# A change to a kernel

A Trainium2 kernel in Tile for eight cores. Each change is traced through the code before it is run; then its result is given, and at the end why.

## The reference

~~~python
import math
import jax, jax.numpy as jnp
from jax import lax
import numpy as np
D_MODEL = 1024
BATCH = 1
SEQ = 512
DEPTH = 2
CHUNK = 64
Q_BLOCK = 128
N_MIXERS = 2
ATTN_HEADS = 8
ATTN_HEAD_DIM = 64
ATTN_WIDTH = ATTN_HEADS * 2 * ATTN_HEAD_DIM
ROPE_DIM = ATTN_HEAD_DIM // 4
ROPE_THETA = 500000.0
CONV_WIDTH = 3
CONV_CH = D_MODEL
D_FF = -(-8 * D_MODEL // (3 * 256)) * 256
ALPHA = (2 * DEPTH) ** 0.25
BETA = (8 * DEPTH) ** -0.25
N_ATTN_LAYERS = (DEPTH + 1) // 2
N_CONV_LAYERS = DEPTH // 2
LN_EPS = 1e-5
NEG_INF = -1e30
kernel_name = "hybrid_diffattn_shortconv_deepnorm"
def layer_norm(x, g, b):
    xf = x.astype(jnp.float32)
    mu = jnp.mean(xf, axis=-1, keepdims=True)
    xc = xf - mu
    var = jnp.mean(xc * xc, axis=-1, keepdims=True)
    y = xc * lax.rsqrt(var + LN_EPS) * g.astype(jnp.float32) + b.astype(jnp.float32)
    return y.astype(x.dtype)
def rms_norm(x, g):
    xf = x.astype(jnp.float32)
    y = xf * lax.rsqrt(jnp.mean(xf * xf, axis=-1, keepdims=True) + LN_EPS) * g.astype(jnp.float32)
    return y.astype(x.dtype)
def rope_tables(seq):
    pos = jnp.arange(seq, dtype=jnp.float32)
    inv = ROPE_THETA ** (-jnp.arange(0, ROPE_DIM, 2, dtype=jnp.float32) / ROPE_DIM)
    ang = pos[:, None] * inv[None, :]
    return jnp.cos(ang), jnp.sin(ang)
def partial_rotary(x, cos, sin):
    half = ROPE_DIM // 2
    c = cos[None, :, None, None, :].astype(x.dtype)
    s = sin[None, :, None, None, :].astype(x.dtype)
    x1 = x[..., :half]
    x2 = x[..., half:ROPE_DIM]
    rot = jnp.concatenate([x1 * c - x2 * s, x2 * c + x1 * s], axis=-1)
    return jnp.concatenate([rot, x[..., ROPE_DIM:]], axis=-1)
def lambda_init_fn(layer_idx):
    return 0.8 - 0.6 * math.exp(-0.3 * layer_idx)
def diff_attention(x, w_qkv, w_o, lq1, lk1, lq2, lk2, g_sub, lam_init):
    B, S, _ = x.shape
    H, Dh = ATTN_HEADS, ATTN_HEAD_DIM
    qkv = jnp.einsum('bsd,de->bse', x, w_qkv)
    q = qkv[..., :ATTN_WIDTH].reshape(B, S, H, 2, Dh)
    k = qkv[..., ATTN_WIDTH:2 * ATTN_WIDTH].reshape(B, S, H, 2, Dh)
    v = qkv[..., 2 * ATTN_WIDTH:].reshape(B, S, H, 2 * Dh)
    cos, sin = rope_tables(S)
    q = partial_rotary(q, cos, sin) * (Dh ** -0.5)
    k = partial_rotary(k, cos, sin)
    f32 = jnp.float32
    lam = (jnp.exp(jnp.sum(lq1.astype(f32) * lk1.astype(f32)))
           - jnp.exp(jnp.sum(lq2.astype(f32) * lk2.astype(f32))) + lam_init)
    nb = S // Q_BLOCK
    q_blocks = jnp.moveaxis(q.reshape(B, nb, Q_BLOCK, H, 2, Dh), 1, 0)
    key_chunk = jnp.arange(S) // CHUNK
    def one_block(args):
        q_blk, bi = args
        s = jnp.einsum('bqhcd,bkhcd->bhcqk', q_blk, k).astype(f32)
        q_chunk = (bi * Q_BLOCK + jnp.arange(Q_BLOCK)) // CHUNK
        mask = key_chunk[None, :] <= q_chunk[:, None]
        s = jnp.where(mask, s, NEG_INF)
        p = jax.nn.softmax(s, axis=-1)
        a = p[:, :, 0] - lam * p[:, :, 1]
        return jnp.einsum('bhqk,bkhe->bqhe', a.astype(v.dtype), v)
    o = lax.map(one_block, (q_blocks, jnp.arange(nb)))
    o = jnp.moveaxis(o, 0, 1).reshape(B, S, H, 2 * Dh)
    o = rms_norm(o, g_sub) * (1.0 - lam_init)
    return jnp.einsum('bse,ed->bsd', o.reshape(B, S, ATTN_WIDTH), w_o)
def short_gated_conv(x, w_in, w_conv, w_out):
    bcx = jnp.einsum('bsd,de->bse', x, w_in)
    b_gate = bcx[..., :CONV_CH]
    c_gate = bcx[..., CONV_CH:2 * CONV_CH]
    xt = bcx[..., 2 * CONV_CH:]
    u = c_gate * xt
    y = lax.conv_general_dilated(
        u, w_conv[:, None, :], window_strides=(1,),
        padding=[(CONV_WIDTH - 1, 0)],
        dimension_numbers=('NWC', 'WIO', 'NWC'),
        feature_group_count=CONV_CH)
    return jnp.einsum('bsc,cd->bsd', b_gate * y, w_out)
def swiglu(x, w_gate, w_up, w_down):
    h = jax.nn.silu(jnp.einsum('bsd,df->bsf', x, w_gate)) * jnp.einsum('bsd,df->bsf', x, w_up)
    return jnp.einsum('bsf,fd->bsd', h, w_down)
def setup_float32(seed: int = 0) -> dict:
    key = jax.random.key(0)
    ks = jax.random.split(key, 18)
    f32 = jnp.float32
    def nrm(k, shape, scale):
        return jax.random.normal(k, shape, f32) * scale
    NA, NC, Dh = N_ATTN_LAYERS, N_CONV_LAYERS, ATTN_HEAD_DIM
    return {
        'x': nrm(ks[0], (BATCH, SEQ, D_MODEL), 1.0),
        'attn_w_qkv': nrm(ks[1], (NA, D_MODEL, 3 * ATTN_WIDTH), D_MODEL ** -0.5),
        'attn_w_o': nrm(ks[2], (NA, ATTN_WIDTH, D_MODEL), ATTN_WIDTH ** -0.5 * BETA),
        'attn_lambda_q1': nrm(ks[3], (NA, Dh), 0.1),
        'attn_lambda_k1': nrm(ks[4], (NA, Dh), 0.1),
        'attn_lambda_q2': nrm(ks[5], (NA, Dh), 0.1),
        'attn_lambda_k2': nrm(ks[6], (NA, Dh), 0.1),
        'attn_subln_g': 1.0 + nrm(ks[7], (NA, 2 * Dh), 0.02),
        'conv_w_in': nrm(ks[8], (NC, D_MODEL, 3 * CONV_CH), D_MODEL ** -0.5),
        'conv_w': nrm(ks[9], (NC, CONV_WIDTH, CONV_CH), CONV_WIDTH ** -0.5),
        'conv_w_out': nrm(ks[10], (NC, CONV_CH, D_MODEL), CONV_CH ** -0.5 * BETA),
        'ffn_w_gate': nrm(ks[11], (DEPTH, D_MODEL, D_FF), D_MODEL ** -0.5),
        'ffn_w_up': nrm(ks[12], (DEPTH, D_MODEL, D_FF), D_MODEL ** -0.5),
        'ffn_w_down': nrm(ks[13], (DEPTH, D_FF, D_MODEL), D_FF ** -0.5 * BETA),
        'ln1_g': 1.0 + nrm(ks[14], (DEPTH, D_MODEL), 0.02),
        'ln1_b': nrm(ks[15], (DEPTH, D_MODEL), 0.02),
        'ln2_g': 1.0 + nrm(ks[16], (DEPTH, D_MODEL), 0.02),
        'ln2_b': nrm(ks[17], (DEPTH, D_MODEL), 0.02),
    }
def reference_float32(x, attn_w_qkv, attn_w_o, attn_lambda_q1, attn_lambda_k1, attn_lambda_q2,
              attn_lambda_k2, attn_subln_g, conv_w_in, conv_w, conv_w_out,
              ffn_w_gate, ffn_w_up, ffn_w_down, ln1_g, ln1_b, ln2_g, ln2_b):
    h = x
    for i in range(DEPTH):
        j = i // N_MIXERS
        if i % N_MIXERS == 0:
            m = diff_attention(h, attn_w_qkv[j], attn_w_o[j], attn_lambda_q1[j],
                               attn_lambda_k1[j], attn_lambda_q2[j], attn_lambda_k2[j],
                               attn_subln_g[j], lambda_init_fn(i))
        else:
            m = short_gated_conv(h, conv_w_in[j], conv_w[j], conv_w_out[j])
        h = layer_norm(ALPHA * h + m, ln1_g[i], ln1_b[i])
        h = layer_norm(ALPHA * h + swiglu(h, ffn_w_gate[i], ffn_w_up[i], ffn_w_down[i]),
                       ln2_g[i], ln2_b[i])
    return h
_drawn_inputs = setup_float32
def setup_float32(seed=0):
    import zlib
    import numpy as np
    out = dict(_drawn_inputs(seed))
    spreads = {}
    factors = {'attn_lambda_q1': 6.489,
     'attn_lambda_k1': 4.713,
     'attn_lambda_q2': 8.0,
     'attn_subln_g': 8.0}
    for name, (base, spread) in spreads.items():
        noise = np.random.default_rng([zlib.crc32(name.encode()), seed]).standard_normal(out[name].shape)
        drawn = base * np.exp(spread * noise) if base else spread * noise
        out[name] = __import__('jax').numpy.asarray(drawn.astype(out[name].dtype))
    for name, factor in factors.items():
        out[name] = (out[name] * factor).astype(out[name].dtype)
    return out
def setup_inputs():
    return {k: jnp.asarray(v).astype(jnp.bfloat16) for k, v in setup_float32(0).items()}
def reference(**inputs):
    out = reference_float32(**{k: v.astype(jnp.float32) for k, v in inputs.items()})
    return jax.tree.map(lambda v: v.astype(jnp.bfloat16), out)
~~~

## The kernel

This version passes the check below.

~~~python
import math
from contextlib import ExitStack
import ml_dtypes
import numpy as np
import concourse.bass as bass
from concourse import mybir
A8 = ("core_a", "core_b", "hbm")
BF = mybir.dt.bfloat16
F32 = mybir.dt.float32
I32 = mybir.dt.int32
ACT = mybir.ActivationFunctionType
ALU = mybir.AluOpType
AX = mybir.AxisListType
ALPHA = 4.0 ** 0.25
EPS = 1e-5
LAM_INIT = 0.2
GROUPS = [list(range(8))]
def input_shard_spec():
    return {
        "attn_w_o": (None, A8, None),
        "conv_w": (None, None, A8),
        "conv_w_out": (None, A8, None),
        "ffn_w_gate": (None, None, A8),
        "ffn_w_up": (None, None, A8),
        "ffn_w_down": (None, A8, None),
    }
def _consts():
    ident = np.eye(128, dtype=np.float32)
    p = np.arange(128)
    avg = ((p[:, None] % 32) == (p[None, :] % 32)).astype(np.float32) * 0.25
    pos = np.arange(512, dtype=np.float32)
    inv = np.float32(500000.0) ** (-np.arange(0, 16, 2, dtype=np.float32) / np.float32(16))
    ang = pos[:, None] * inv[None, :]
    c, s = np.cos(ang), np.sin(ang)
    ct = np.concatenate([c, c], -1).reshape(4, 128, 1, 16)
    st = np.concatenate([-s, s], -1).reshape(4, 128, 1, 16)
    ct = np.broadcast_to(ct, (4, 128, 4, 16)).transpose(1, 0, 2, 3).reshape(128, 256)
    st = np.broadcast_to(st, (4, 128, 4, 16)).transpose(1, 0, 2, 3).reshape(128, 256)
    u = np.zeros((128, 128), np.float32)
    v = np.zeros((128, 128), np.float32)
    for r in (0, 64):
        u[r, :64] = 1.0
        v[r, 64:] = -1e30
    f32c = np.concatenate([ident, avg, ct, st], 1).astype(np.float32)
    bfc = np.concatenate([ident, u, v], 1).astype(ml_dtypes.bfloat16)
    return np.ascontiguousarray(f32c), np.ascontiguousarray(bfc)
def kernel(tc, ins, outs):
    nc = tc.nc
    x = ins["x"]
    out = outs[0]
    f32c, bfc = _consts()
    f32d = nc.inline_tensor(f32c, name="cf32")
    bfd = nc.inline_tensor(bfc, name="cbf16")
    pid = nc.sync.partition_id()
    with ExitStack() as es:
        P1 = es.enter_context(tc.sbuf_pool(name="p1", bufs=1))
        W2 = es.enter_context(tc.sbuf_pool(name="w2", bufs=2))
        W4 = es.enter_context(tc.sbuf_pool(name="w4", bufs=4))
        PB = es.enter_context(tc.tile_pool(name="pb", bufs=4, space=bass.MemoryType.PSUM))
        PM = es.enter_context(tc.tile_pool(name="pm", bufs=2, space=bass.MemoryType.PSUM))
        PS = es.enter_context(tc.tile_pool(name="ps", bufs=2, space=bass.MemoryType.PSUM))
        cb = P1.tile([128, 384], BF, name="cb")
        cf = P1.tile([128, 768], F32, name="cf")
        xt = [P1.tile([128, 1024], BF, name=f"x{i}") for i in range(4)]
        wq = P1.tile([128, 8, 384], BF, name="wq")
        wqv = ins["attn_w_qkv"][0].rearrange("(k p) (j h f) -> p k j h f", p=128, j=3, h=8)
        nc.sync.dma_start(out=xt[0][:], in_=x[0, 0:128, :])
        nc.scalar.dma_start(out=cb[:], in_=bfd[:, :])
        for j in range(3):
            nc.sync.dma_start(out=wq[:, :, j * 128:(j + 1) * 128], in_=wqv[:, :, j, bass.ds(pid, 1), :].rearrange("p k h f -> p k (h f)"))
        nc.scalar.dma_start(out=xt[1][:], in_=x[0, 128:256, :])
        nc.scalar.dma_start(out=cf[:], in_=f32d[:, :])
        for i in (2, 3):
            nc.sync.dma_start(out=xt[i][:], in_=x[0, i * 128:(i + 1) * 128, :])
        idb, um, vm = cb[:, 0:128], cb[:, 128:256], cb[:, 256:384]
        idf, avg = cf[:, 0:128], cf[:, 128:256]
        ctab, stab = cf[:, 256:512], cf[:, 512:768]
        lamv = P1.tile([128, 4, 64], BF, name="lamv")
        for i, n in enumerate(("attn_lambda_q1", "attn_lambda_k1", "attn_lambda_q2", "attn_lambda_k2")):
            nc.scalar.dma_start(out=lamv[:, i, :], in_=ins[n][0:1, :].broadcast_to([128, 64]))
        gsub = P1.tile([128, 1], BF, name="gsub")
        nc.scalar.dma_start(out=gsub[:], in_=ins["attn_subln_g"].rearrange("o e -> e o"))
        wo = P1.tile([128, 1024], BF, name="wo")
        nc.sync.dma_start(out=wo[:], in_=ins["attn_w_o"][0])
        xown = x[0].rearrange("(t s r a) (q c) -> t r q s a c", t=2, s=2, r=8, a=16, q=4)
        res0 = []
        for t in range(2):
            r = P1.tile([128, 256], BF, name=f"res0_{t}")
            for q in range(4):
                for s in range(2):
                    nc.sync.dma_start(
                        out=r[q * 32 + s * 16:q * 32 + s * 16 + 16, :],
                        in_=xown[t, bass.ds(pid, 1), q, s].rearrange("r a c -> (r a) c"),
                    )
            res0.append(r)
        gt, bt = {}, {}
        for nm in ("ln1", "ln2"):
            for l in range(2):
                for kind, d in (("g", gt), ("b", bt)):
                    tl = P1.tile([128, 256], BF, name=f"{nm}{kind}{l}")
                    src = ins[f"{nm}_{kind}"][l].rearrange("(q o c) -> q o c", q=4, o=1)
                    for q in range(4):
                        nc.scalar.dma_start(out=tl[q * 32:(q + 1) * 32, :], in_=src[q].broadcast_to([32, 256]))
                    d[nm, l] = tl
        wg, wu, wd = [], [], []
        def load_ffn(l):
            g = P1.tile([128, 8, 352], BF, name=f"wg{l}")
            u = P1.tile([128, 8, 352], BF, name=f"wu{l}")
            d = P1.tile([128, 3, 1024], BF, name=f"wd{l}")
            for h in range(2):
                nc.sync.dma_start(out=g[:, 4 * h:4 * h + 4], in_=ins["ffn_w_gate"][l].rearrange("(k p) f -> p k f", p=128)[:, 4 * h:4 * h + 4])
                nc.sync.dma_start(out=u[:, 4 * h:4 * h + 4], in_=ins["ffn_w_up"][l].rearrange("(k p) f -> p k f", p=128)[:, 4 * h:4 * h + 4])
            for k in range(2):
                nc.sync.dma_start(out=d[:, k], in_=ins["ffn_w_down"][l, k * 128:(k + 1) * 128, :])
            nc.sync.dma_start(out=d[0:96, 2], in_=ins["ffn_w_down"][l, 256:352, :])
            wg.append(g), wu.append(u), wd.append(d)
        load_ffn(0)
        wi = P1.tile([128, 8, 384], BF, name="wi")
        wiv = ins["conv_w_in"][0].rearrange("(k p) (j h f) -> p k j h f", p=128, j=3, h=8)
        for j in range(3):
            nc.sync.dma_start(out=wi[:, :, j * 128:(j + 1) * 128], in_=wiv[:, :, j, bass.ds(pid, 1), :].rearrange("p k h f -> p k (h f)"))
        wc = P1.tile([128, 3], BF, name="wc")
        nc.sync.dma_start(out=wc[:], in_=ins["conv_w"][0].rearrange("j c -> c j"))
        wco = P1.tile([128, 1024], BF, name="wco")
        nc.sync.dma_start(out=wco[:], in_=ins["conv_w_out"][0])
        load_ffn(1)
        lp = P1.tile([128, 2, 64], F32, name="lp")
        nc.vector.tensor_mul(lp[:], lamv[:, 0::2, :], lamv[:, 1::2, :])
        ls = P1.tile([128, 2], F32, name="ls")
        nc.vector.tensor_reduce(ls[:], lp[:], axis=AX.X, op=ALU.add)
        le = P1.tile([128, 2], F32, name="le")
        nc.scalar.activation(le[:], ls[:], ACT.Exp)
        nlam = P1.tile([128, 1], F32, name="nlam")
        nc.vector.scalar_tensor_tensor(nlam[:], le[:, 1:2], -LAM_INIT, le[:, 0:1], op0=ALU.add, op1=ALU.subtract)
        gs8 = P1.tile([128, 1], F32, name="gs8")
        nc.vector.tensor_scalar_mul(gs8[:], gsub[:], 1.0 - LAM_INIT)
        wcf = P1.tile([128, 3], F32, name="wcf")
        nc.vector.tensor_copy(wcf[:], wc[:])
        ub = P1.tile([128, 514], F32, name="ub")
        nc.gpsimd.memset(ub[:, 0:2], 0.0)
        def rsqrt(y, v, tag):
            hv = W2.tile([128, 1], F32, name=f"rq_h{tag}")
            nc.vector.tensor_scalar_mul(hv[:], v[:], -0.5)
            cur = W2.tile([128, 1], I32, name=f"rq_s{tag}")
            nc.vector.tensor_scalar(cur[:], v[:].bitcast(I32), -0.5, 1597463007.0, ALU.mult, ALU.add)
            cur = cur[:].bitcast(F32)
            for i in range(3):
                a = W2.tile([128, 1], F32, name=f"rq_a{tag}")
                nc.vector.tensor_scalar(a[:], cur, cur, hv[:], ALU.mult, ALU.mult)
                nxt = y if i == 2 else W2.tile([128, 1], F32, name=f"rq_y{tag}")
                nc.vector.tensor_scalar(nxt[:], a[:], 1.5, cur, ALU.add, ALU.mult)
                cur = nxt[:]
        xT0 = P1.tile([128, 8, 512], BF, name="xT0")
        qkT = P1.tile([128, 2, 512], BF, name="qkT")
        qkv = [P1.tile([128, 384], BF, name=f"qkv{i}") for i in range(4)]
        def qkv_tile(ti):
            pt = PM.tile([128, 8, 128], BF, name="pm")
            for k in range(8):
                nc.tensor.transpose(pt[:, k, :], xt[ti][:, k * 128:(k + 1) * 128], idb)
            sl = slice(ti * 128, (ti + 1) * 128)
            nc.vector.tensor_copy(xT0[:, 0:4, sl], pt[:, 0:4, :])
            nc.scalar.copy(xT0[:, 4:8, sl], pt[:, 4:8, :])
            pq = PB.tile([128, 384], F32, name="pb")
            for k in range(8):
                nc.tensor.matmul(pq[:], xT0[:, k, sl], wq[:, k, :], start=(k == 0), stop=(k == 7))
            o = qkv[ti]
            nc.scalar.copy(o[:], pq[:])
            pv = pq[:, 0:256].rearrange("p (g d) -> p g d", g=4)
            cs = ctab[:, ti * 64:(ti + 1) * 64].rearrange("p (g d) -> p g d", g=4)
            sn = stab[:, ti * 64:(ti + 1) * 64].rearrange("p (g d) -> p g d", g=4)
            t1 = W2.tile([128, 4, 16], F32, name="rt1")
            t2 = W2.tile([128, 4, 16], F32, name="rt2")
            nc.vector.tensor_mul(t1[:], pv[:, :, 0:16], cs)
            nc.vector.tensor_mul(t2[:, :, 0:8], pv[:, :, 8:16], sn[:, :, 0:8])
            nc.vector.tensor_mul(t2[:, :, 8:16], pv[:, :, 0:8], sn[:, :, 8:16])
            nc.vector.tensor_add(o[:, 0:256].rearrange("p (g d) -> p g d", g=4)[:, :, 0:16], t1[:], t2[:])
            pk = PS.tile([128, 2, 128], BF, name="ps")
            for j in range(2):
                nc.tensor.transpose(pk[:, j, :], o[:, j * 128:(j + 1) * 128], idb)
            nc.vector.tensor_copy(qkT[:, :, sl], pk[:])
        oT = [P1.tile([128, 256], BF, name=f"oT{t}") for t in range(2)]
        def attn_q(ti):
            n = (ti + 1) * 128
            sl = slice(ti * 128, (ti + 1) * 128)
            mx = W2.tile([128, 2], F32, name="mx")
            ss = W2.tile([128, 2], F32, name="ss")
            sc = []
            for c in range(2):
                cp = slice(c * 64, (c + 1) * 64)
                ps = PB.tile([128, 512], F32, name="pb")
                nc.tensor.matmul(ps[:, n - 128:n], qkT[cp, 0, sl], qkT[cp, 1, n - 128:n], start=True, stop=False)
                nc.tensor.matmul(ps[:, n - 128:n], um[cp, :], vm[cp, :], start=False, stop=True)
                if n > 128:
                    nc.tensor.matmul(ps[:, 0:n - 128], qkT[cp, 0, sl], qkT[cp, 1, 0:n - 128], start=True, stop=True)
                nc.vector.reduce_max(mx[:, c:c + 1], ps[:, 0:n], axis=AX.X)
                sc.append(ps)
            nm = W2.tile([128, 2], F32, name="nm")
            nc.vector.tensor_scalar_mul(nm[:], mx[:], -0.125)
            es_ = []
            for c in range(2):
                e = W2.tile([128, 512], BF, name=f"e{c}")
                nc.scalar.activation(e[:, 0:n], sc[c][:, 0:n], ACT.Exp, bias=nm[:, c:c + 1], scale=0.125, accum_out=ss[:, c:c + 1])
                es_.append(e)
            cc = W2.tile([128, 1], F32, name="ccf")
            nc.vector.reciprocal(cc[:], ss[:, 1:2])
            cf2 = W2.tile([128, 1], F32, name="ccf2")
            nc.vector.tensor_scalar(cf2[:], ss[:, 0:1], cc[:], nlam[:], ALU.mult, ALU.mult)
            a = W2.tile([128, 512], BF, name="am")
            nc.vector.scalar_tensor_tensor(a[:, 0:n], es_[1][:, 0:n], cf2[:], es_[0][:, 0:n], op0=ALU.mult, op1=ALU.add)
            pt = PM.tile([128, 4, 128], BF, name="pm")
            for b in range(ti + 1):
                nc.tensor.transpose(pt[:, b, :], a[:, b * 128:(b + 1) * 128], idb)
            aT = W2.tile([128, 4, 128], BF, name="aT")
            nc.scalar.copy(aT[:, 0:ti + 1, :], pt[:, 0:ti + 1, :])
            po = PS.tile([128, 128], F32, name="ps")
            for b in range(ti + 1):
                nc.tensor.matmul(po[:], aT[:, b, :], qkv[b][:, 256:384], start=(b == 0), stop=(b == ti))
            sq = W2.tile([128, 128], BF, name="sq")
            s2 = W2.tile([128, 1], F32, name="s2")
            nc.scalar.activation(sq[:], po[:], ACT.Square, accum_out=s2[:])
            ev = W2.tile([128, 1], F32, name="ev")
            nc.vector.tensor_scalar(ev[:], ss[:, 0:1], ss[:, 0:1], EPS, ALU.mult, ALU.mult)
            vv = W2.tile([128, 1], F32, name="vv")
            nc.vector.tensor_scalar(vv[:], s2[:], 1.0 / 128, ev[:], ALU.mult, ALU.add)
            rr = W2.tile([128, 1], F32, name="rr")
            rsqrt(rr, vv, 'q')
            on = W2.tile([128, 128], BF, name="on")
            nc.vector.tensor_scalar_mul(on[:], po[:], rr[:])
            pT = PS.tile([128, 128], BF, name="ps")
            nc.tensor.transpose(pT[:], on[:], idb)
            nc.scalar.mul(oT[ti // 2][:, (ti % 2) * 128:(ti % 2) * 128 + 128], pT[:], gs8[:])
        evac_flip = [0]
        def evac(dst, src):
            evac_flip[0] ^= 1
            if evac_flip[0]:
                nc.vector.tensor_copy(dst, src)
            else:
                nc.scalar.copy(dst, src)
        def project(t, lhs, w, nk, kp):
            pb = W2.tile([128, 4, 2, 256], BF, name=f"pbuf{t}")
            for s in range(2):
                for h in range(2):
                    ps = PB.tile([128, 512], F32, name="pb")
                    for k in range(nk):
                        nc.tensor.matmul(ps[:], lhs(k)[0:kp(k), s * 128:(s + 1) * 128], w(k)[0:kp(k), h * 512:(h + 1) * 512], start=(k == 0), stop=(k == nk - 1))
                    evac(pb[:, 2 * h:2 * h + 2, s, :], ps[:].rearrange("p (q c) -> p q c", q=2))
            return pb
        def ar_ln(t, pb, res, key, last=False):
            rc = W2.tile([128, 8, 256], BF, name=f"rc{t}")
            with tc.collective(replica_groups=GROUPS, shared_outs=[rc[:]], sems=1, stream=f"s{t}") as cc:
                inc = cc.remote_dma_broadcast_einops(
                    rc[:], pb[:].rearrange("p q s c -> p (q s) c"), remote_sem=cc.sems[0],
                    rearrange="R (S a) b c -> S (b a) R c", sizes={"a": 16})
                cc.wait_inc(cc.sems[0], inc, acquire=[rc[:]])
            sm = PS.tile([128, 256], F32, name="ps")
            for r in range(8):
                nc.tensor.matmul(sm[:], idb, rc[:, r, :], start=(r == 0), stop=(r == 7))
            xx = W2.tile([128, 256], F32, name=f"xx{t}")
            nc.vector.scalar_tensor_tensor(xx[:], res[:], ALPHA, sm[:], op0=ALU.mult, op1=ALU.add)
            st = W2.tile([128, 6], F32, name=f"st{t}")
            nc.vector.bn_stats(st[:], xx[:])
            mv = W2.tile([128, 2], F32, name=f"mv{t}")
            nc.vector.bn_aggr(mv[:], st[:])
            nc.vector.scalar_tensor_tensor(mv[:, 1:2], mv[:, 0:1], mv[:, 0:1], mv[:, 1:2], op0=ALU.mult, op1=ALU.add)
            pm = PS.tile([128, 2], F32, name="ps")
            nc.tensor.matmul(pm[:], avg, mv[:], start=True, stop=True)
            mm = W2.tile([128, 2], F32, name=f"mm{t}")
            nc.vector.tensor_copy(mm[:], pm[:])
            va = W2.tile([128, 1], F32, name=f"va{t}")
            nc.vector.scalar_tensor_tensor(va[:], mm[:, 0:1], mm[:, 0:1], mm[:, 1:2], op0=ALU.mult, op1=ALU.subtract, reverse1=True)
            rs = W2.tile([128, 1], F32, name=f"rs{t}")
            nc.vector.tensor_scalar_add(va[:], va[:], EPS)
            rsqrt(rs, va, f's{t}')
            tt = W2.tile([128, 256], F32, name=f"tt{t}")
            nc.vector.scalar_tensor_tensor(tt[:], xx[:], mm[:, 0:1], gt[key][:], op0=ALU.subtract, op1=ALU.mult)
            if last:
                h = W2.tile([128, 256], BF, name=f"hl{t}")
            else:
                h = W2.tile([128, 256], F32, name=f"h{t}")
            nc.vector.scalar_tensor_tensor(h[:], tt[:], rs[:], bt[key][:], op0=ALU.mult, op1=ALU.add)
            if last:
                fin = W2.tile([128, 8, 256], BF, name=f"fin{t}")
                with tc.collective(replica_groups=GROUPS, shared_outs=[fin[:]], sems=1, stream=f"s{t}") as cc:
                    inc = cc.remote_dma_broadcast_einops(fin[:], h[:], remote_sem=cc.sems[0], repeat="R p f -> S p R f")
                    cc.wait_inc(cc.sems[0], inc, acquire=[fin[:]])
                ov = out[0].rearrange("(t s r a) (q c) -> t q s a r c", t=2, s=2, r=8, a=16, q=4)
                for q in range(4):
                    for s in range(2):
                        eng = nc.sync if s == 0 else nc.scalar
                        eng.dma_start(out=ov[t, q, s], in_=fin[q * 32 + s * 16:q * 32 + s * 16 + 16, :, :])
                return None, None
            pT = PS.tile([128, 2, 128], F32, name="ps")
            for b in range(2):
                nc.tensor.transpose(pT[:, b, :], h[:, b * 128:(b + 1) * 128], idf)
            xs = W2.tile([128, 4, 2, 32], BF, name=f"xs{t}")
            nc.vector.tensor_copy(xs[:], pT[:].rearrange("p b (q f) -> p q b f", q=4))
            xg = W2.tile([128, 8, 256], BF, name=f"xg{t}")
            with tc.collective(replica_groups=GROUPS, shared_outs=[xg[:]], sems=1, stream=f"s{t}") as cc:
                inc = cc.remote_dma_broadcast_einops(xg[:], xs[:].rearrange("p q b f -> p (q b f)"), remote_sem=cc.sems[0], repeat="R p f -> S p R f")
                cc.wait_inc(cc.sems[0], inc, acquire=[xg[:]])
            xv = xg[:].rearrange("p r (k s a) -> p k s r a", k=8, s=2)
            return h, xv
        def ffn(t, l, xv):
            hT = W2.tile([128, 3, 256], BF, name=f"hT{t}")
            for fb in range(3):
                m = 128 if fb < 2 else 96
                fs = slice(fb * 128, fb * 128 + m)
                pg = PM.tile([128, 2, 256], F32, name="pm")
                for j, w in enumerate((wg[l], wu[l])):
                    for k in range(8):
                        nc.tensor.matmul(pg[0:m, j, :], w[:, k, fs], xv[:, k], start=(k == 0), stop=(k == 7))
                sg = W2.tile([128, 256], F32, name="sg")
                nc.scalar.activation(sg[0:m], pg[0:m, 0, :], ACT.Silu)
                nc.vector.tensor_mul(hT[0:m, fb, :], sg[0:m], pg[0:m, 1, :])
            return project(t, lambda k: hT[:, k, :], lambda k: wd[l][:, k, :], 3, lambda k: 128 if k < 2 else 96)
        def conv(t, xv):
            pc = PM.tile([128, 2, 256], F32, name="pm")
            for j in (1, 2):
                for k in range(8):
                    nc.tensor.matmul(pc[:, j - 1, :], wi[:, k, j * 128:(j + 1) * 128], xv[:, k], start=(k == 0), stop=(k == 7))
            pbt = PM.tile([128, 256], F32, name="pm")
            for k in range(8):
                nc.tensor.matmul(pbt[:], wi[:, k, 0:128], xv[:, k], start=(k == 0), stop=(k == 7))
            cs = W2.tile([128, 256], F32, name="cs")
            nc.scalar.copy(cs[:], pc[:, 0, :])
            o = t * 256
            nc.vector.tensor_mul(ub[:, o + 2:o + 258], cs[:], pc[:, 1, :])
            y = W2.tile([128, 256], F32, name="yc")
            nc.vector.tensor_scalar_mul(y[:], ub[:, o + 2:o + 258], wcf[:, 2:3])
            y1 = W2.tile([128, 256], F32, name="yc1")
            nc.vector.scalar_tensor_tensor(y1[:], ub[:, o + 1:o + 257], wcf[:, 1:2], y[:], op0=ALU.mult, op1=ALU.add)
            y2 = W2.tile([128, 256], F32, name="yc2")
            nc.vector.scalar_tensor_tensor(y2[:], ub[:, o:o + 256], wcf[:, 0:1], y1[:], op0=ALU.mult, op1=ALU.add)
            yb = W2.tile([128, 256], BF, name=f"yb{t}")
            nc.vector.tensor_mul(yb[:], y2[:], pbt[:])
            return project(t, lambda k: yb[:], lambda k: wco[:], 1, lambda k: 128)
        one = lambda k: 128
        pbs = [None, None]
        for t in range(2):
            qkv_tile(2 * t)
            qkv_tile(2 * t + 1)
            attn_q(2 * t)
            attn_q(2 * t + 1)
            pbs[t] = project(t, lambda k, t=t: oT[t][:], lambda k: wo[:], 1, one)
        res = list(res0)
        for stage, key in (("ffn0", ("ln1", 0)), ("conv", ("ln2", 0)), ("ffn1", ("ln1", 1)), ("end", ("ln2", 1))):
            for t in range(2):
                h, xv = ar_ln(t, pbs[t], res[t], key, last=(stage == "end"))
                res[t] = h
                if stage == "conv":
                    pbs[t] = conv(t, xv)
                elif stage != "end":
                    pbs[t] = ffn(t, int(stage[-1]), xv)
~~~

## The check

Each version is built for the chip and then run in the instruction-level simulator with its race detector on. The run must end, and the outputs must be finite and agree with the reference within bounds. A version can fail by a data race, a semaphore race, a deadlock, NaN or inf, wrong values, a read of memory that it has not written, or a refusal by the build. The simulator fills memory that was never written with NaN and refuses most reads of bytes that still belong to an earlier tile. Tile gives a tile its slot at its first write; tiles of one tag take their slots in the order in which the code first writes them, while other ready work may be reordered; a deadlock over slots is found when the kernel is built. The race detector takes semaphore waits and drains, with what follows from them, as order. Queue order serves between TensorE's matmuls and transposes, except in the row-tile case below; on another engine it does not order a compute instruction's write after an earlier compute instruction's read, whatever the distance. It also counts as data races, when nothing orders them, two engines on one PSUM bank and 32-partition quadrant, reads included; two matmuls from different row tiles of one tiling mode into one bank and quadrant; and two Pool instructions in which different Q7 cores both read or both write the same 16 partitions, the cores being counted from each operand's start partition. A wait on an engine's compute instruction covers its earlier compute instructions. Most reads of SBUF or PSUM bytes last written under another tensor's name are refused, padding included.

## Change 1, to the kernel above

~~~diff
--- before.py
+++ after.py
@@ -11,7 +11,7 @@
 ACT = mybir.ActivationFunctionType
 ALU = mybir.AluOpType
 AX = mybir.AxisListType
-ALPHA = 4.0 ** 0.25
+ALPHA = 4.0 ** (1.0 / 1024)
 EPS = 1e-5
 LAM_INIT = 0.2
 GROUPS = [list(range(8))]
@@ -27,7 +27,7 @@
 def _consts():
     ident = np.eye(128, dtype=np.float32)
     p = np.arange(128)
-    avg = ((p[:, None] % 32) == (p[None, :] % 32)).astype(np.float32) * 0.25
+    avg = ((p[:, None] % 32) == (p[None, :] % 32)).astype(np.float32) * (1.0 / 1024)
     pos = np.arange(512, dtype=np.float32)
     inv = np.float32(500000.0) ** (-np.arange(0, 16, 2, dtype=np.float32) / np.float32(16))
     ang = pos[:, None] * inv[None, :]
@@ -64,12 +64,15 @@
         xt = [P1.tile([128, 1024], BF, name=f"x{i}") for i in range(4)]
         wq = P1.tile([128, 8, 384], BF, name="wq")
         wqv = ins["attn_w_qkv"][0].rearrange("(k p) (j h f) -> p k j h f", p=128, j=3, h=8)
+        def load_qkv(h):
+            for j in range(3):
+                nc.sync.dma_start(out=wq[:, 4 * h:4 * h + 4, j * 128:(j + 1) * 128], in_=wqv[:, 4 * h:4 * h + 4, j, bass.ds(pid, 1), :].rearrange("p k h f -> p k (h f)"))
         nc.sync.dma_start(out=xt[0][:], in_=x[0, 0:128, :])
         nc.scalar.dma_start(out=cb[:], in_=bfd[:, :])
-        for j in range(3):
-            nc.sync.dma_start(out=wq[:, :, j * 128:(j + 1) * 128], in_=wqv[:, :, j, bass.ds(pid, 1), :].rearrange("p k h f -> p k (h f)"))
-        nc.scalar.dma_start(out=xt[1][:], in_=x[0, 128:256, :])
+        load_qkv(0)
         nc.scalar.dma_start(out=cf[:], in_=f32d[:, :])
+        nc.sync.dma_start(out=xt[1][:], in_=x[0, 128:256, :])
+        load_qkv(1)
         for i in (2, 3):
             nc.sync.dma_start(out=xt[i][:], in_=x[0, i * 128:(i + 1) * 128, :])
         idb, um, vm = cb[:, 0:128], cb[:, 128:256], cb[:, 256:384]
@@ -77,31 +80,26 @@
         ctab, stab = cf[:, 256:512], cf[:, 512:768]
         lamv = P1.tile([128, 4, 64], BF, name="lamv")
         for i, n in enumerate(("attn_lambda_q1", "attn_lambda_k1", "attn_lambda_q2", "attn_lambda_k2")):
-            nc.scalar.dma_start(out=lamv[:, i, :], in_=ins[n][0:1, :].broadcast_to([128, 64]))
+            nc.gpsimd.dma_start(out=lamv[:, i, :], in_=ins[n][0:1, :].broadcast_to([128, 64]))
         gsub = P1.tile([128, 1], BF, name="gsub")
-        nc.scalar.dma_start(out=gsub[:], in_=ins["attn_subln_g"].rearrange("o e -> e o"))
+        nc.gpsimd.dma_start(out=gsub[:], in_=ins["attn_subln_g"].rearrange("o e -> e o"))
         wo = P1.tile([128, 1024], BF, name="wo")
         nc.sync.dma_start(out=wo[:], in_=ins["attn_w_o"][0])
-        xown = x[0].rearrange("(t s r a) (q c) -> t r q s a c", t=2, s=2, r=8, a=16, q=4)
+        xown = x[0].rearrange("(t r j) (q c) -> t r q j c", t=2, r=8, j=32, q=4)
         res0 = []
         for t in range(2):
             r = P1.tile([128, 256], BF, name=f"res0_{t}")
-            for q in range(4):
-                for s in range(2):
-                    nc.sync.dma_start(
-                        out=r[q * 32 + s * 16:q * 32 + s * 16 + 16, :],
-                        in_=xown[t, bass.ds(pid, 1), q, s].rearrange("r a c -> (r a) c"),
-                    )
+            nc.sync.dma_start(out=r[:], in_=xown[t, bass.ds(pid, 1)].rearrange("r q j c -> (r q) j c"))
             res0.append(r)
         gt, bt = {}, {}
-        for nm in ("ln1", "ln2"):
-            for l in range(2):
+        def load_gb():
+            for nm in ("ln1", "ln2"):
                 for kind, d in (("g", gt), ("b", bt)):
-                    tl = P1.tile([128, 256], BF, name=f"{nm}{kind}{l}")
-                    src = ins[f"{nm}_{kind}"][l].rearrange("(q o c) -> q o c", q=4, o=1)
-                    for q in range(4):
-                        nc.scalar.dma_start(out=tl[q * 32:(q + 1) * 32, :], in_=src[q].broadcast_to([32, 256]))
-                    d[nm, l] = tl
+                    for l in range(2):
+                        tl = P1.tile([128, 256], BF, name=f"{nm}{kind}{l}")
+                        src = ins[f"{nm}_{kind}"][l].rearrange("(q o c) -> q o c", q=4, o=1)
+                        nc.sync.dma_start(out=tl[:], in_=src.broadcast_to([4, 32, 256]))
+                        d[nm, l] = tl[:]
         wg, wu, wd = [], [], []
         def load_ffn(l):
             g = P1.tile([128, 8, 352], BF, name=f"wg{l}")
@@ -115,6 +113,7 @@
             nc.sync.dma_start(out=d[0:96, 2], in_=ins["ffn_w_down"][l, 256:352, :])
             wg.append(g), wu.append(u), wd.append(d)
         load_ffn(0)
+        load_gb()
         wi = P1.tile([128, 8, 384], BF, name="wi")
         wiv = ins["conv_w_in"][0].rearrange("(k p) (j h f) -> p k j h f", p=128, j=3, h=8)
         for j in range(3):
@@ -136,20 +135,14 @@
         nc.vector.tensor_scalar_mul(gs8[:], gsub[:], 1.0 - LAM_INIT)
         wcf = P1.tile([128, 3], F32, name="wcf")
         nc.vector.tensor_copy(wcf[:], wc[:])
+        epst = P1.tile([128, 1], F32, name="epst")
+        nc.vector.memset(epst[:], EPS)
         ub = P1.tile([128, 514], F32, name="ub")
-        nc.gpsimd.memset(ub[:, 0:2], 0.0)
-        def rsqrt(y, v, tag):
-            hv = W2.tile([128, 1], F32, name=f"rq_h{tag}")
-            nc.vector.tensor_scalar_mul(hv[:], v[:], -0.5)
-            cur = W2.tile([128, 1], I32, name=f"rq_s{tag}")
-            nc.vector.tensor_scalar(cur[:], v[:].bitcast(I32), -0.5, 1597463007.0, ALU.mult, ALU.add)
-            cur = cur[:].bitcast(F32)
-            for i in range(3):
-                a = W2.tile([128, 1], F32, name=f"rq_a{tag}")
-                nc.vector.tensor_scalar(a[:], cur, cur, hv[:], ALU.mult, ALU.mult)
-                nxt = y if i == 2 else W2.tile([128, 1], F32, name=f"rq_y{tag}")
-                nc.vector.tensor_scalar(nxt[:], a[:], 1.5, cur, ALU.add, ALU.mult)
-                cur = nxt[:]
+        nc.vector.memset(ub[:, 0:2], 0.0)
+        def nat(ap):
+            return ap.rearrange("p (r s a) -> p r s a", r=8, s=2)
+        def perm(ap):
+            return ap.rearrange("p (s r a) -> p r s a", s=2, r=8)
         xT0 = P1.tile([128, 8, 512], BF, name="xT0")
         qkT = P1.tile([128, 2, 512], BF, name="qkT")
         qkv = [P1.tile([128, 384], BF, name=f"qkv{i}") for i in range(4)]
@@ -223,12 +216,14 @@
             vv = W2.tile([128, 1], F32, name="vv")
             nc.vector.tensor_scalar(vv[:], s2[:], 1.0 / 128, ev[:], ALU.mult, ALU.add)
             rr = W2.tile([128, 1], F32, name="rr")
-            rsqrt(rr, vv, 'q')
+            nc.scalar.activation(vv[:], vv[:], ACT.Ln)
+            nc.scalar.activation(rr[:], vv[:], ACT.Exp, scale=-0.5)
             on = W2.tile([128, 128], BF, name="on")
             nc.vector.tensor_scalar_mul(on[:], po[:], rr[:])
             pT = PS.tile([128, 128], BF, name="ps")
             nc.tensor.transpose(pT[:], on[:], idb)
-            nc.scalar.mul(oT[ti // 2][:, (ti % 2) * 128:(ti % 2) * 128 + 128], pT[:], gs8[:])
+            r0 = (ti % 2) * 4
+            nc.scalar.mul(perm(oT[ti // 2][:])[:, r0:r0 + 4], pT[:].rearrange("p (r s a) -> p r s a", r=4, s=2), gs8[:])
         evac_flip = [0]
         def evac(dst, src):
             evac_flip[0] ^= 1
@@ -256,38 +251,34 @@
             for r in range(8):
                 nc.tensor.matmul(sm[:], idb, rc[:, r, :], start=(r == 0), stop=(r == 7))
             xx = W2.tile([128, 256], F32, name=f"xx{t}")
-            nc.vector.scalar_tensor_tensor(xx[:], res[:], ALPHA, sm[:], op0=ALU.mult, op1=ALU.add)
-            st = W2.tile([128, 6], F32, name=f"st{t}")
-            nc.vector.bn_stats(st[:], xx[:])
             mv = W2.tile([128, 2], F32, name=f"mv{t}")
-            nc.vector.bn_aggr(mv[:], st[:])
-            nc.vector.scalar_tensor_tensor(mv[:, 1:2], mv[:, 0:1], mv[:, 0:1], mv[:, 1:2], op0=ALU.mult, op1=ALU.add)
-            pm = PS.tile([128, 2], F32, name="ps")
-            nc.tensor.matmul(pm[:], avg, mv[:], start=True, stop=True)
-            mm = W2.tile([128, 2], F32, name=f"mm{t}")
-            nc.vector.tensor_copy(mm[:], pm[:])
-            va = W2.tile([128, 1], F32, name=f"va{t}")
-            nc.vector.scalar_tensor_tensor(va[:], mm[:, 0:1], mm[:, 0:1], mm[:, 1:2], op0=ALU.mult, op1=ALU.subtract, reverse1=True)
-            rs = W2.tile([128, 1], F32, name=f"rs{t}")
-            nc.vector.tensor_scalar_add(va[:], va[:], EPS)
-            rsqrt(rs, va, f's{t}')
+            nc.vector.scalar_tensor_tensor(xx[:], res[:], ALPHA, sm[:], op0=ALU.mult, op1=ALU.add, accum_out=mv[:, 0:1])
+            sq = W2.tile([128, 256], BF, name=f"sqx{t}")
+            nc.scalar.activation(sq[:], xx[:], ACT.Square, accum_out=mv[:, 1:2])
+            mm = PS.tile([128, 2], F32, name="ps")
+            nc.tensor.matmul(mm[:], avg, mv[:], start=True, stop=True)
+            nb = W2.tile([128, 2], F32, name=f"nb{t}")
+            nc.vector.tensor_copy(nb[:, 0:1], mm[:, 0:1])
+            nc.vector.scalar_tensor_tensor(nb[:, 1:2], mm[:, 0:1], nb[:, 0:1], epst[:], op0=ALU.mult, op1=ALU.subtract, reverse1=True)
+            rs = W2.tile([128, 2], F32, name=f"rs{t}")
+            nc.scalar.activation(rs[:, 0:1], mm[:, 1:2], ACT.Ln, bias=nb[:, 1:2])
+            nc.scalar.activation(rs[:, 1:2], rs[:, 0:1], ACT.Exp, scale=-0.5)
             tt = W2.tile([128, 256], F32, name=f"tt{t}")
-            nc.vector.scalar_tensor_tensor(tt[:], xx[:], mm[:, 0:1], gt[key][:], op0=ALU.subtract, op1=ALU.mult)
+            nc.vector.scalar_tensor_tensor(tt[:], xx[:], nb[:, 0:1], gt[key], op0=ALU.subtract, op1=ALU.mult)
             if last:
                 h = W2.tile([128, 256], BF, name=f"hl{t}")
             else:
                 h = W2.tile([128, 256], F32, name=f"h{t}")
-            nc.vector.scalar_tensor_tensor(h[:], tt[:], rs[:], bt[key][:], op0=ALU.mult, op1=ALU.add)
+            nc.vector.scalar_tensor_tensor(h[:], tt[:], rs[:, 1:2], bt[key], op0=ALU.mult, op1=ALU.add)
             if last:
                 fin = W2.tile([128, 8, 256], BF, name=f"fin{t}")
                 with tc.collective(replica_groups=GROUPS, shared_outs=[fin[:]], sems=1, stream=f"s{t}") as cc:
                     inc = cc.remote_dma_broadcast_einops(fin[:], h[:], remote_sem=cc.sems[0], repeat="R p f -> S p R f")
                     cc.wait_inc(cc.sems[0], inc, acquire=[fin[:]])
-                ov = out[0].rearrange("(t s r a) (q c) -> t q s a r c", t=2, s=2, r=8, a=16, q=4)
+                ov = out[0].rearrange("(t r j) (q c) -> t q j r c", t=2, r=8, j=32, q=4)
                 for q in range(4):
-                    for s in range(2):
-                        eng = nc.sync if s == 0 else nc.scalar
-                        eng.dma_start(out=ov[t, q, s], in_=fin[q * 32 + s * 16:q * 32 + s * 16 + 16, :, :])
+                    eng = nc.sync if q % 2 == 0 else nc.scalar
+                    eng.dma_start(out=ov[t, q], in_=fin[q * 32:(q + 1) * 32, :, :])
                 return None, None
             pT = PS.tile([128, 2, 128], F32, name="ps")
             for b in range(2):
@@ -298,7 +289,7 @@
             with tc.collective(replica_groups=GROUPS, shared_outs=[xg[:]], sems=1, stream=f"s{t}") as cc:
                 inc = cc.remote_dma_broadcast_einops(xg[:], xs[:].rearrange("p q b f -> p (q b f)"), remote_sem=cc.sems[0], repeat="R p f -> S p R f")
                 cc.wait_inc(cc.sems[0], inc, acquire=[xg[:]])
-            xv = xg[:].rearrange("p r (k s a) -> p k s r a", k=8, s=2)
+            xv = xg[:].rearrange("p r (k j) -> p k r j", k=8)
             return h, xv
         def ffn(t, l, xv):
             hT = W2.tile([128, 3, 256], BF, name=f"hT{t}")
@@ -310,8 +301,15 @@
                     for k in range(8):
                         nc.tensor.matmul(pg[0:m, j, :], w[:, k, fs], xv[:, k], start=(k == 0), stop=(k == 7))
                 sg = W2.tile([128, 256], F32, name="sg")
-                nc.scalar.activation(sg[0:m], pg[0:m, 0, :], ACT.Silu)
-                nc.vector.tensor_mul(hT[0:m, fb, :], sg[0:m], pg[0:m, 1, :])
+                sp = W2.tile([128, 256], F32, name="sp")
+                nc.scalar.activation(sg[0:m], pg[0:m, 0, :], ACT.Exp, scale=-1.0)
+                nc.vector.tensor_scalar(sg[0:m], sg[0:m], 1e30, 1.0, ALU.min, ALU.add)
+                nc.scalar.activation(sp[0:m], sg[0:m], ACT.Ln)
+                sr = W2.tile([128, 256], F32, name="sr")
+                nc.scalar.activation(sr[0:m], sp[0:m], ACT.Exp, scale=-1.0)
+                s2 = W2.tile([128, 256], F32, name="sgu")
+                nc.vector.tensor_mul(s2[0:m], sr[0:m], pg[0:m, 0, :])
+                nc.vector.tensor_mul(perm(hT[0:m, fb, :]), nat(s2[0:m]), nat(pg[0:m, 1, :]))
             return project(t, lambda k: hT[:, k, :], lambda k: wd[l][:, k, :], 3, lambda k: 128 if k < 2 else 96)
         def conv(t, xv):
             pc = PM.tile([128, 2, 256], F32, name="pm")
@@ -332,7 +330,7 @@
             y2 = W2.tile([128, 256], F32, name="yc2")
             nc.vector.scalar_tensor_tensor(y2[:], ub[:, o:o + 256], wcf[:, 0:1], y1[:], op0=ALU.mult, op1=ALU.add)
             yb = W2.tile([128, 256], BF, name=f"yb{t}")
-            nc.vector.tensor_mul(yb[:], y2[:], pbt[:])
+            nc.vector.tensor_mul(perm(yb[:]), nat(y2[:]), nat(pbt[:]))
             return project(t, lambda k: yb[:], lambda k: wco[:], 1, lambda k: 128)
         one = lambda k: 128
         pbs = [None, None]
@@ -342,12 +340,13 @@
             attn_q(2 * t)
             attn_q(2 * t + 1)
             pbs[t] = project(t, lambda k, t=t: oT[t][:], lambda k: wo[:], 1, one)
-        res = list(res0)
-        for stage, key in (("ffn0", ("ln1", 0)), ("conv", ("ln2", 0)), ("ffn1", ("ln1", 1)), ("end", ("ln2", 1))):
-            for t in range(2):
-                h, xv = ar_ln(t, pbs[t], res[t], key, last=(stage == "end"))
-                res[t] = h
-                if stage == "conv":
-                    pbs[t] = conv(t, xv)
-                elif stage != "end":
-                    pbs[t] = ffn(t, int(stage[-1]), xv)
+        with tc.manual_schedule(engines={mybir.EngineType.Pool}):
+            res = list(res0)
+            for stage, key in (("ffn0", ("ln1", 0)), ("conv", ("ln2", 0)), ("ffn1", ("ln1", 1)), ("end", ("ln2", 1))):
+                for t in range(2):
+                    h, xv = ar_ln(t, pbs[t], res[t], key, last=(stage == "end"))
+                    res[t] = h
+                    if stage == "conv":
+                        pbs[t] = conv(t, xv)
+                    elif stage != "end":
+                        pbs[t] = ffn(t, int(stage[-1]), xv)
~~~

### Trace

1. The diff, in order.
 - `ALPHA` becomes `4.0 ** (1.0 / 1024)`.
 - `avg` in `_consts` takes the factor `1.0 / 1024`.
 - `wq` is loaded in two halves of k, and `xt[1]` moves to the sync queue.
 - `lamv` and `gsub` loads move to gpsimd.
 - `xown`/`res0` use a new token split, with one DMA per t.
 - `load_gb` loads the g/b tiles with one broadcast DMA each, after `load_ffn(0)`.
 - `rsqrt` goes; `epst`, `nat` and `perm` come; the memset of `ub[:, 0:2]` moves to VectorE.
 - `attn_q` uses Ln/Exp and writes `oT` permuted.
 - `ar_ln` takes sums through `accum_out`, with new tiles `sqx{t}`, `nb{t}`, `rs{t}` and PSUM `mm` in tag `ps`.
 - The last store and `xv` get new index orders.
 - `ffn` builds silu from Exp and Ln, with tiles `sp`, `sr`, `sgu`.
 - `conv` writes `yb` permuted.
 - The stage loop sits under `manual_schedule` for Pool.

2. ALPHA. The only kernel use is `scalar_tensor_tensor(xx[:], res[:], ALPHA, sm[:], op0=ALU.mult, op1=ALU.add, ...)`. The reference has `ALPHA = (2 * DEPTH) ** 0.25` with DEPTH 2, so 4^0.25 = 1.41421. The new constant is 4^(1/1024) = exp(1.38629/1024) = 1.00135. Does any other line make up a factor 1.412 on the residual? `res0` is loaded raw from `x`; later `res[t] = h`, the plain normalised output; `sm` is the plain sum of eight partials through `idb`. Nothing else scales either term. Layer norm removes a common scale, but here only one of two terms changes, so their mix changes.

3. The size of that change. In the first norm, h has spread 1. The attention output is rms-normalised, times a gain about 8, times 0.8, and `w_o` carries BETA = 0.5, so m has spread about 3.2. The angle of the mix has tangent 1.414/3.2 = 0.44 in the reference and 1.001/3.2 = 0.31 here: 23.8 against 17.4 degrees, a shift near 0.11 of the unit-spread output. Stages two, three and four repeat it: with m near 0.3 the angle is 12 degrees against 16.7, another 0.08. Over four norms the error is of order 0.1 to 0.2, on every token, far above bf16 rounding of about 0.004. The values stay finite.

4. avg. Does 1/1024 suit the new statistics? `accum_out=mv[:, 0:1]` is a sum over 256 columns, and the mask `p % 32` joins four partitions, one per q: 4 × 256 = 1024 = D_MODEL. The old code fed means, so 0.25 was right there. The mean and E[x²] come out right. `reverse1=True` gives `nb[:,1:2]` = EPS − mu², and Ln takes `mm[:,1:2]` plus that bias: var + EPS. Exp with −0.5 is its inverse root. This place agrees with the reference.

5. PSUM in `ar_ln`. `mm` is read by VectorE twice and then by ScalarE. Could both be on the bank at once? The Ln needs `nb[:, 1:2]` as bias, written by the last VectorE reader, so the ScalarE read follows it by a data dependency. Each VectorE instruction names one PSUM tensor: `mm[:, 0:1]` with `nb` and `epst` in SBUF. Legal by the Trainium skill's PSUM page, which allows one PSUM tensor input.

6. Token order. `perm` puts natural token r·32+s·16+a at column s·128+r·16+a. `project` takes 128 columns for s, so partition r·16+a. The broadcast `R (S a) b c -> S (b a) R c` sends rank r the partition q·32+s·16+a = q·32+j. `xown` as `(t r j)` gives q·32+j the token r·32+j: first trip rank 0, tokens 0 to 31; rank 3, 96 to 127; rank 7, 224 to 255. For `attn_q`, ti = 1 gives r0 = 4, so the second 128 tokens fill r = 4..7. `xv` as `p k r j` is natural order, which the shifted reads of `ub` need. The store `(t r j)` matches. Closed.

7. `ffn`. exp(−g) is capped at 1e30, plus 1, then Ln and Exp(−1): the sigmoid. `sgu` multiplies g, and the second product multiplies up. Each VectorE instruction has at most one PSUM input. Rows 96 to 127 of `hT[:, 2]` stay unwritten, and `kp(2)` = 96 keeps them unread. Closed.

8. First writes. `epst` is written by VectorE whole before `nb`; `ub[:, 0:2]` before `conv`. `gt`/`bt` are stored as `tl[:]` and used without a further slice; `load_gb` runs before `ar_ln` is called. `wq` halves cover k 0..3 and 4..7, so all eight matmuls read written bytes.

9. DMA shapes. `out=r[:]` is [128, 256] against [4, 32, 256], and `tl[:]` likewise. Counts agree: 32768 each, in row-major order q, j, c. Whether the builder takes unequal dims is not printed; no failure follows from the lines. `fin[q * 32:(q + 1) * 32]` against `j r c` is [32, 8, 256] on both sides.

10. Space. Large fixed tiles add to about 83.75 KiB: weights 22 + 12 + 6 + 6 + 2 + 2, `xT0` 8, `xt` 8, the rest small. W2 adds about 116: `pbuf`, `rc`, `fin`, `xg` 16 each, the FFN temporaries 8, conv 8, others. With about 1.5 for tiny tiles the total is near 201 of 208 KiB; the growth is about 8 and it fits.

11. Pool. Under manual scheduling its stage work keeps the written order, t = 0 then t = 1 in each stage; each collective depends only on earlier program work, so no cycle shows. The removed Pool memset takes no wait that others used.

12. Weighing. Layout, statistics and PSUM order close; the DMA shapes are the one open build question. The residual factor 1.00135 in place of 1.41421 acts on every schedule and every token. The forecast is a run that ends with finite outputs too far from the reference.

Verdict before the run: it gives wrong values (chance of passing: 4 in 100).

### Result

The version gave wrong values.

~~~text
AssertionError: relative error 2.232545e-01 > 2e-2
assert 0.22325450122055399 < 0.02
~~~

## Trying a fix

Step 2 already found this fault. The message's relative error 2.232545e-01 against the bound 2e-2 fits the residual factor `ALPHA = 4.0 ** (1.0 / 1024)`, about 1.00135, where the reference has 1.41421. Restoring the exponent 0.25 is the repair; `avg` keeps its 1.0 / 1024, by step 4.

~~~diff
--- before.py
+++ after.py
@@ -12,5 +12,5 @@
 ALU = mybir.AluOpType
 AX = mybir.AxisListType
-ALPHA = 4.0 ** (1.0 / 1024)
+ALPHA = 4.0 ** 0.25
 EPS = 1e-5
 LAM_INIT = 0.2
~~~

With `ALPHA` at 1.41421 each of the four norms mixes `res` and `sm` as the reference does. The patch adds no tile, wait or instruction, and the version already built and ran to the comparison, so space and ordering held. What remains is a smaller numeric fault that the large error hid, for example in the permuted layouts or the Ln and Exp forms; steps 4, 6 and 7 close those, so the risk is small. Chance of passing: 95 in 100.

The patched version passed the check.

The pass confirms that the residual weight alone kept the version outside the bound; the permuted layouts, the statistics and the Ln and Exp forms stay within it. It does not show how much error is left below the bound, and the patched version was not run on a chip. The patch cures the fault. It takes back one constant and gives up no overlap and nothing else of the change; the kernel uses `ALPHA` at no other place.

## Why change 1 failed

The rule that decides is the reference's own definition, `ALPHA = (2 * DEPTH) ** 0.25`: a weight on one of the two terms that a layer norm receives has to match it, since the norm removes only a scale common to both. Before the change the constant held that value. A chip would compute the same wrong mix, since the constant is an operand of the instruction; not run.

The trace in hindsight. The forecast was right. Steps 2 and 3 decided it, with "of order 0.1 to 0.2" against a measured 0.223, and the patched version passed with that one constant restored.

Step 3 is off for one norm: "m near 0.3" fits the two SwiGLU branches, but by the reference's weight scales the conv branch has a spread near 0.5, so that norm shifts by about 0.12 and not 0.08; the forecast does not turn on it. Step 1 lists `rs{t}` among the new tiles, but the kernel already had it with one column and the change gives it two. Step 9 left the unequal DMA shapes open; the run reached a comparison, so the build takes them.

To carry over. When a change replaces several constants with one new factor, check each against the reference: 1/1024 suits an average over 1024 columns, but not the exponent of a residual weight.
